# A change to a kernel

A Trainium2 kernel in Tile. Each change is traced through the code before it is run; then its result is given, and at the end why.

## The inputs

From the reference program:

~~~python
D_MODEL = 1024
BATCH = 1
SEQ = 512
DEPTH = 2
GRID_W = 64
CTX_LEN = 256
HEAD_DIM = 64
NA_HEADS = 6
NA_DIM = NA_HEADS * HEAD_DIM
NA_ROWS = 8
NA_COLS = 16
NA_QBLOCK = 16
NA_KSPAN = 32
HG_HEADS = 6
HG_DK = 64
HG_DV = 64
HG_DIM = HG_HEADS * HG_DV
HG_CHUNK = 64
CONV_DIM = 256
CONV_WIDTH = 3
MIX_DIM = NA_DIM + HG_DIM + CONV_DIM
N_EXPERTS = 16
EXPERT_DIM = 512
EC_CAPACITY_FACTOR = 2
ROPE_BASE = 10000.0
NORM_EPS = 1e-6
N_MOD = 6
N_A_LAYERS = DEPTH // 2
N_B_LAYERS = DEPTH - N_A_LAYERS
A_HEADS = D_MODEL // (2 * HEAD_DIM)
A_VDIM = 2 * HEAD_DIM
A_QK_WIDTH = A_HEADS * 2 * HEAD_DIM
A_V_WIDTH = A_HEADS * A_VDIM
B_HEADS = D_MODEL // HEAD_DIM
B_WIDTH = B_HEADS * HEAD_DIM
FFN_HIDDEN = 256 * ((8 * D_MODEL // 3 + 255) // 256)
BLOCK_Q = 128
NUM_BUCKETS = 32
MAX_DISTANCE = 128
N_MOD_2 = 9
EPS = 1e-6
_drawn_inputs = setup_inputs
def setup_inputs(seed=0):
    out = dict(first_inputs(seed))
    for name, value in second_inputs(seed + 1).items():
        if name != "x":
            out[name + "_2"] = value
    return out
def setup_inputs(seed=0):
    import zlib
    import numpy as np
    out = dict(_drawn_inputs(seed))
    spreads = {}
    factors = {'na_q_norm': 8.0,
     'na_k_norm': 8.0,
     'na_rpb': 6.395,
     'hg_norm': 3.269,
     'norm_g_2': 7.381,
     'a_lambda_2': 37.638,
     'a_subln_g_2': 25.517,
     'kv_ada_b_2': 7.976,
     'kv_norm_g_2': 8.0,
     'final_g_2': 8.079}
    for name, (base, spread) in spreads.items():
        noise = np.random.default_rng([zlib.crc32(name.encode()), seed]).standard_normal(out[name].shape)
        drawn = base * np.exp(spread * noise) if base else spread * noise
        out[name] = jnp.asarray(drawn.astype(out[name].dtype))
    for name, factor in factors.items():
        out[name] = (out[name] * factor).astype(out[name].dtype)
    return out
~~~

## The kernel

This version passes the check below. Parts that the changes do not touch are left out, as marked.

~~~python
import math
from contextlib import ExitStack, contextmanager
import numpy as np
import concourse.bass as bass
import concourse.tile as tile
from concourse import mybir
F32 = mybir.dt.float32
F32R = mybir.dt.float32r
I32 = mybir.dt.int32
BF16 = mybir.dt.bfloat16
AF = mybir.ActivationFunctionType
OP = mybir.AluOpType
AX = mybir.AxisListType
D, T, TC, KD = 1024, 512, 256, 8
TA = T + TC
CHUNKS = (8, 7, 7)
NEG = -1.0e30
KSTART = (0, 8, 24, 32)
EPS = 1e-6
LATER = 8000
def vec_layout():
    off, n = {}, 0
# ... lines 23 to 40 left out
VEC, NVEC = vec_layout()
class Slots:
    def __init__(self, pool, bufs):
        self.pool, self.bufs = pool, bufs
    def tile(self, shape, dtype, tag, name=None, bufs=None):
        return self.pool.tile(list(shape), dtype, tag=tag, name=name or tag, bufs=bufs or self.bufs[tag])
class Net:
    def __init__(self, tc, es, a, out):
        self.tc, self.nc, self.a, self.out = tc, tc.nc, a, out
        self.n = 0
        self.background, self.last, self.due = [], None, 0
        self.thread = "f", "small"
        self.cp = es.enter_context(tc.tile_pool(name="cp", bufs=1))
        self.sp = es.enter_context(tc.tile_pool(name="sp", bufs=1))
        self.rp = es.enter_context(tc.tile_pool(name="rp", bufs=2))
        self.wp = es.enter_context(tc.tile_pool(name="wp", bufs=3))
        self.gp = es.enter_context(tc.tile_pool(name="gp", bufs=2))
        self.ap = Slots(es.enter_context(tc.tile_pool(name="ap", bufs=1)), {"h": 16, "c": 24, "x": 8})
    def mark(self, label):
        pass
    @contextmanager
    def phase(self, name, sb, ps):
        with self.tc.tile_pool(name=name, bufs=1, reuse_waits="tile") as s, self.psum(name, ps):
            old, self.tp = getattr(self, "tp", None), Slots(s, sb)
            yield
            self.tp = old
    @contextmanager
    def psum(self, name, ps):
        if not ps:
            yield
            return
        with self.tc.tile_pool(name=name + "ps", bufs=1, space=bass.MemoryType.PSUM, reuse_waits="tile") as p:
            old, self.pp = getattr(self, "pp", None), Slots(p, ps)
            yield
            self.pp = old
    def later(self, by=LATER):
        return self.tc.high_priority(offset=-by)
    def bank(self, tag=None):
        return self.pp.tile([128, 512], F32, tag or self.thread[0])
    @contextmanager
    def on(self, psum, small):
        old, self.thread = self.thread, (psum, small)
        yield
        self.thread = old
    def tmp(self, tag, n=T, dtype=F32, name=None):
        return (self.tp if tag in self.tp.bufs else self.ap).tile([128, n], dtype, tag, name)
    def raw(self, src):
        t = self.rp.tile([128, 2048], F32, tag="raw", name="raw")
        n = src.shape[-1]
        self.nc.sync.dma_start(t[:, :n], src)
        return t[:, :n]
    def const(self, name, shape, src=None):
        t = self.cp.tile(list(shape), F32, name=name)
        if src is not None:
            self.nc.sync.dma_start(t, src)
        return t
    def small(self, w=8):
        tag = self.thread[1]
        return self.sp.tile([128, 16], F32, tag=tag, name=tag, bufs={"small": 20, "hsmall": 10}[tag])[:, :w]
    def vec(self, name, i=0, w=1):
        o, _ = VEC[name]
        return self.vecs[:, o + i:o + i + w]
    def consts(self):
        nc, a = self.nc, self.a
        self.vecs = self.const("vecs", (128, NVEC), a["vecs"])
        self.ident = self.const("ident", (128, 128), a["ident"])
        self.halves = self.const("halves", (128, 2), a["halves"])
        self.ones = self.cp.tile([128, 1], F32, name="ones")
        nc.vector.memset(self.ones, 1.0)
        self.junk = self.cp.tile([128, 512], BF16, name="junk")
        self.mods = {}
    def cond(self, name):
        cb = self.gp.tile([128, D], F32, tag="cb", name="cb", bufs=2)
        src = self.a[name]
        def load():
            self.paced(self.nc.gpsimd.dma_start(cb, bass.AP(tensor=src.tensor, offset=src.offset, ap=[[0, 128], [1, D]])), True)
            self.nc.scalar.activation(cb, cb, AF.Silu)
            yield
        return cb, load()
    def gemv(self, wT, tiles, targets):
        nc = self.nc
        before = None
        for t in list(tiles) + [None]:
            if t is not None:
                g = self.gp.tile([128, D], F32, tag="g", name="g")
                self.paced(nc.gpsimd.dma_start(g, wT[t]), t - tiles[0] < 2)
            if before is not None:
                for cb, dst, bias in targets:
                    at = dst[:, before[1]:before[1] + 1]
                    w = self.junk.shape[-1]
                    part = self.sp.tile([128, 2], F32, tag="part", name="part", bufs=4)
# ... lines 132 to 143 left out
    def paced(self, ins, wait=False):
        if self.last is not None:
            self.tc.add_manual_dep(ins.ins, self.last.ins.name, mybir.DependencyInfo(
                mybir.DependencyClass.Sync if wait else mybir.DependencyClass.NoSync, mybir.DependencyReason.DATA), reason="paced")
    def fill(self, n):
        self.due += n
        while self.due >= 1 and self.background:
            try:
                next(self.background[0])
                self.due -= 1
            except StopIteration:
                self.background.pop(0)
        self.due %= 1
    def drain(self, *jobs):
        while any(j in self.background for j in jobs):
            self.fill(1)
    def first_mods(self):
# ... lines 161 to 166 left out
        for k in range(KD):
            w = self.tmp("slab", 2 * D)
            nc.sync.dma_start(w, self.a["mod0"][k])
            for j in range(4):
# ... lines 171 to 181 left out
    def split(self, src, nk):
        hi, lo = [], []
        for k0 in range(0, nk, 4):
            n = min(4, nk - k0)
            wh = self.wp.tile([128, 4, 128], F32R, tag="wh", name="wh")
            wl = self.wp.tile([128, 4, 128], F32R, tag="wl", name="wl")
            self.split_act(src[:, k0:k0 + n], wh[:, :n], wl[:, :n])
            hi += [wh[:, k] for k in range(n)]
            lo += [wl[:, k] for k in range(n)]
        return hi, lo
    def split_act(self, src, hi, lo):
        self.nc.scalar.activation(hi, src, AF.Copy)
        self.nc.vector.tensor_tensor(lo, src, hi.bitcast(F32), op=OP.subtract)
    def mm3(self, out, w, h, ks, first=True, last=True):
        nc = self.nc
        (wh, wl), (hh, hl) = w, h
        ks = list(ks)
        for k in ks:
            nc.tensor.matmul(out, wh[k], hh[k], start=(first and k == ks[0]), stop=False)
            nc.tensor.matmul(out, wh[k], hl[k], start=False, stop=False)
            self.last = nc.tensor.matmul(out, wl[k], hh[k], start=False, stop=(last and k == ks[-1]))
# ... lines 203 to 215 left out
    def newton(self, y, v):
        nc = self.nc
        w = v.shape[-1]
        nc.vector.tensor_scalar(y.bitcast(I32), v.bitcast(I32), -0.5, 1597463007.0, op0=OP.mult, op1=OP.add)
        t = self.small(w)
        for _ in range(3):
            nc.vector.tensor_mul(t, y, y)
            nc.vector.scalar_tensor_tensor(t, t, -0.5, v, op0=OP.mult, op1=OP.mult)
            nc.vector.scalar_tensor_tensor(y, t, 1.5, y, op0=OP.add, op1=OP.mult)
# ... lines 225 to 238 left out
    def spread(self, y, paced=False):
        nt = y.shape[-1]
        r = self.bank()[:, :nt * 128]
        for i in range(nt):
            t = self.nc.tensor.transpose(r[:, i * 128:(i + 1) * 128], y[:, i:i + 1].to_broadcast([128, 128]), self.ident)
            if paced:
                self.paced(t)
        return r
    def stats(self, x):
        st = {}
        for k in range(KD):
            self.sq_add(st, x[k], k)
        return st
    def normed(self, x, r, A, B, split=True, pool=None, tag=None):
# ... lines 253 to 256 left out
        for k in range(KD):
            if split:
                d = self.tmp("t", n)
                nc.vector.scalar_tensor_tensor(d, x[k], A[:, k:k + 1], r, op0=OP.mult, op1=OP.mult)
                hi, lo = pool.tile([128, n], F32R, tag), pool.tile([128, n], F32R, tag)
# ... lines 262 to 264 left out
            else:
                hi = pool.tile([128, n], F32, tag)
# ... lines 267 to 270 left out
    def mod_scale(self, w, sc):
        t = self.cp.tile([128, KD], F32, name=f"ms{self.n}")
        self.n += 1
        self.nc.vector.scalar_tensor_tensor(t, sc, 1.0, w, op0=OP.add, op1=OP.mult)
        return t
    def residual(self, x, k, p, gate, st):
        self.nc.vector.scalar_tensor_tensor(x[k], p, gate[:, k:k + 1], x[k], op0=OP.mult, op1=OP.add)
        if st is not None:
            self.sq_add(st, x[k], k)
    def transposed(self, dst, src, n, tag=None):
        nc = self.nc
        p = self.bank(tag)
        for j in range(n):
            nc.tensor.transpose(p[:, j * 128:(j + 1) * 128], src[:, j * 128:(j + 1) * 128], self.ident)
        nc.scalar.activation(dst, p[:, :n * 128].rearrange("p (j m) -> p j m", m=128), AF.Copy)
    def split_mix(self, mix):
        hh, hl = [None] * KD, [None] * KD
        for k in range(KD):
            hh[k], hl[k] = self.ap.tile([128, T], F32R, "h"), self.ap.tile([128, T], F32R, "h")
            self.split_act(mix[k], hh[k], hl[k])
        return hh, hl
    def project(self, w, nf, h, evac, ks=range(KD)):
        for f2 in range(nf // 2):
            r = self.raw(w[f2]).rearrange("p (e k m) -> p e k m", e=2, k=8)
            for e in range(2):
                ws = self.split(r[:, e], 8)
                b = self.bank("m")
                self.mm3(b, ws, h, ks)
                evac(2 * f2 + e, b)
                self.fill(self.rate)
                yield
    def mixer_consts(self):
        a = self.a
        for n, shape in (("rot", (128, 128)), ("cos", (128, T)), ("sin", (128, T)), ("namask", (128, 3, 32)),
                         ("finemask", (128, 6, 32))):
            t = self.tp.pool.tile(list(shape), F32, name=n)
            self.nc.sync.dma_start(t, a[n])
            setattr(self, n, t)
    def lower_bounds(self):
        nc = self.nc
        self.lb = {}
        for dr in range(2):
# ... lines 313 to 315 left out
            t = self.cp.tile([128, 16], F32, name=f"lb{dr}")
# ... lines 317 to 326 left out
    def mixers(self, l, h, hc):
# ... lines 328 to 334 left out
        def take(n):
            self.mark(f"w_in{l}")
            with self.later():
                for _ in range(n):
                    next(cols)
        for p in range(3):
            take(5)
            self.mark(f"hgrn{l}{p}")
            with self.on("s", "hsmall"):
                self.hgrn(l, p, hg[p], mix, mixc, need)
            take(3)
# ... lines 346 to 350 left out
    def mix_in(self, l, h, hc, na, hg, cv, mix, mixc, need):
        nc = self.nc
        w = self.a[f"w_in{l}"]
        for f2 in range(15):
            raw = self.raw(w[f2]).rearrange("p (e k m) -> p e k m", e=2, k=8)
            for e in range(2):
                n, p = ORDER[2 * f2 + e]
                ctx = need or n in ("nk", "nv", "hf", "hb", "hi")
                with self.later(-LATER - 400 if l + f2 + e == 0 else -1000):
                    ws = self.split(raw[:, e], 8)
                b, bc = self.bank("m"), self.bank("m")[:, :TC] if ctx else None
                for ks in (range(4), range(4, 8)):
                    for o, v in ((b, h), (bc, hc)):
                        if o is not None:
                            self.mm3(o, ws, v, ks, ks[0] == 0, ks[-1] == 7)
                if n[0] == "n":
                    for key, s in (("l", b), ("c", bc)):
# ... lines 368 to 454 left out
    def na_bias_load(self, l, p):
        nb = self.tp.tile([128, 2, 265], F32, "nb")
        w = self.a[f"rpb{l}"]
        for r in range(8):
            self.nc.sync.dma_start(
                nb[16 * r:16 * r + 16],
                bass.AP(tensor=w.tensor, offset=w.offset + 2 * p * 520 + r * 31, ap=[[1, 16], [520, 2], [1, 265]]))
        return nb
    def na_bias(self, nb, e, v):
        s = nb[:, e, 8 * v:8 * v + 249]
        view = bass.AP(tensor=s.tensor, offset=s.offset + 7 * 31 + 31, ap=[s.ap[0], [-31, 8], [-1, 32]])
        t = self.tp.tile([128, 8, 32], F32, "bias")
        self.nc.vector.tensor_tensor(t, view, self.namask[:, v].unsqueeze(1).to_broadcast([128, 8, 32]), op=OP.add)
        return t
    def na_attention(self, l, p, d, mix, mixc, need):
# ... lines 470 to 474 left out
        m = mix[p] = self.ap.tile([128, T], F32, "x", "mix")
        mv = m.rearrange("p (r j c) -> p j r c", r=8, j=4)
        def scores(j):
            v = (0, 1, 1, 2)[j]
            S = []
# ... lines 480 to 520 left out
    def ctx_attention(self, p, d, mixc):
        nc = self.nc
        P = {}
        m = mixc[p] = self.ap.tile([128, TC], F32, "c", "mixc")
        def scores(i):
            qs = slice(128 * i, 128 * i + 128)
            for e in range(2):
                es = slice(64 * e, 64 * e + 64)
                b = self.bank()[:, :TC]
                nc.tensor.matmul(b, d["nq", "o"][es, qs], d["nk", "o"][es], start=True, stop=True)
                t, sm = self.tmp("ne", TC), self.small(4)
                nc.vector.tensor_reduce(sm[:, 0:1], b, axis=AX.X, op=OP.max, negate=True)
                nc.scalar.activation(t, b, AF.Exp, bias=sm[:, 0:1], accum_out=sm[:, 1:2])
                nc.vector.reciprocal(sm[:, 2:3], sm[:, 1:2])
                nc.vector.tensor_scalar(t, t, sm[:, 2:3], None, op0=OP.mult)
                P[i, e] = t
# ... lines 537 to 554 left out
    def conv(self, l, n, p, b, bc, d, mix, mixc):
        nc = self.nc
        o, _ = VEC[f"conv_w{l}"]
        for key, s in (("l", b), ("c", bc)):
# ... lines 559 to 564 left out
            elif n == "cu":
                z = d[key]
                nc.vector.tensor_mul(z, z, s)
                y = self.ap.tile([128, m], F32, "x" if key == "l" else "c", "mix")
# ... lines 569 to 576 left out
    def hg_gates(self, l, p, S):
# ... lines 578 to 585 left out
        if l:
            for dr in range(2):
                A, C, CA = self.lb[dr]
# ... lines 589 to 591 left out
            for dr in range(2):
                A, C, CA = self.lb[dr]
# ... lines 594 to 603 left out
        if l:
            for dr in range(2):
                C = self.lb[dr][1][:, p:p + 1]
                nc.scalar.activation(ls[:, dr], z[:, dr], AF.Exp, bias=C)
            C = [self.lb[dr][1][:, p:p + 1] for dr in range(2)]
# ... lines 609 to 616 left out
    def hgrn(self, l, p, d, mix, mixc, need):
# ... lines 618 to 620 left out
        m = mix[3 + p] = self.ap.tile([128, T], F32, "x", "mix")
        o = [None, m[:, :256], m[:, 256:]]
        segs, gs = [m], [d["hg"][:, TC:]]
        if need:
            o[0] = mixc[3 + p] = self.ap.tile([128, TC], F32, "c", "mixc")
            segs, gs = [m, o[0]], [d["hg"][:, TC:], d["hg"][:, :TC]]
        dk = self.small(12).rearrange("p (s c) -> p s c", s=2)
        nc.scalar.activation(dk, tot, AF.Exp)
        vt = self.tmp("hvt", TA).rearrange("p (c m) -> p c m", c=6)
        self.transposed(vt[:, :2], d["hi"][:, :TC], 2)
        self.transposed(vt[:, 2:], d["hi"][:, TC:], 4)
        kv = kv.rearrange("p (s c m) -> p s c m", s=2, c=6)
        for g in range(3):
            self.hg_sums(g, S, tot, vt, kv)
        orders = ((0, 1, 2, 3, 4, 5), (1, 0, 5, 4, 3, 2))
        for dr in range(2):
            od = orders[dr]
            for i in range(1, 5):
                nc.vector.scalar_tensor_tensor(kv[:, dr, od[i]], kv[:, dr, od[i - 1]], dk[:, dr, od[i]:od[i] + 1],
                                               kv[:, dr, od[i]], op0=OP.mult, op1=OP.add)
        for g in range(0 if need else 1, 3):
            sl = slice(256 * g, 256 * g + 256)
            qt = self.tmp("t1").rearrange("p (s t) -> p s t", s=2)
            nc.scalar.activation(qt[:, 0], S[:, 1, sl], AF.Exp)
            self.hg_rest(qt[:, 1], tot[:, 1], S[:, 2], g)
            nc.vector.tensor_tensor(qt, qt, q[:, sl].unsqueeze(1).to_broadcast([128, 2, 256]), op=OP.mult)
            sc = self.hg_scores(g, q, S, ks)
            po = self.bank()[:, :256]
            for e in range(2):
                es = slice(64 * e, 64 * e + 64)
                first = True
                for i in range(2):
                    c, cs = 2 * g + i, slice(128 * i, 128 * i + 128)
                    ops = [(vt[:, c, es], sc[:, e, i])]
                    for dr in range(2):
                        if c != orders[dr][0]:
                            before = orders[dr][orders[dr].index(c) - 1]
                            ops.append((kv[es, dr, before], qt[es, dr, cs]))
                    for lhsT, rhs in ops:
                        nc.tensor.matmul(po[es, cs], lhsT, rhs, start=first, stop=False, skip_group_check=True)
                        first = False
            nc.scalar.activation(o[g], po, AF.Copy)
        for s, g, rb in zip(segs, gs, self.head_rstd(segs, 64, "hx")):
            nc.vector.scalar_tensor_tensor(s, s, self.vec(f"hg_norm{l}"), rb, op0=OP.mult, op1=OP.mult)
            nc.vector.tensor_mul(s, s, g)
    def hg_rest(self, dst, tot, c, g):
        for i in range(2):
            n = 2 * g + i
            self.nc.scalar.activation(dst[:, 128 * i:128 * i + 128], c[:, 128 * n:128 * n + 128], AF.Exp, scale=-1.0,
                                      bias=tot[:, n:n + 1])
    def hg_sums(self, g, S, tot, vt, kv):
        nc = self.nc
        sl = slice(256 * g, 256 * g + 256)
        pk = self.bank()
        ke = self.tmp("t1").rearrange("p (s t) -> p s t", s=2)
        self.hg_rest(ke[:, 0], tot[:, 0], S[:, 0], g)
        nc.scalar.activation(ke[:, 1], S[:, 3, sl], AF.Exp)
        for dr in range(2):
            for i in range(2):
                nc.tensor.transpose(pk[:, (2 * dr + i) * 128:(2 * dr + i + 1) * 128], ke[:, dr, i * 128:(i + 1) * 128],
                                    self.ident)
        kt = self.tmp("kt").rearrange("p (c m) -> p c m", c=4)
        nc.scalar.activation(kt, pk.rearrange("p (c m) -> p c m", c=4), AF.Copy)
        pv = self.bank()
        for dr in range(2):
            for i in range(2):
                for e in range(2):
                    es = slice(64 * e, 64 * e + 64)
                    nc.tensor.matmul(pv[es, (2 * dr + i) * 64:(2 * dr + i + 1) * 64], kt[:, 2 * dr + i, es],
                                     vt[:, 2 * g + i, es], start=True, stop=True)
        nc.vector.tensor_copy(kv[:, :, 2 * g:2 * g + 2], pv[:, :256].rearrange("p (s c m) -> p s c m", s=2, c=2))
    def hg_scores(self, g, q, S, ks):
        nc = self.nc
        R = [self.bank()[:, :256].rearrange("p (i m) -> p i m", i=2) for _ in range(2)]
        fine = [self.bank()[:, :384].rearrange("p (i l t) -> p i l t", i=2, t=32) for _ in range(2)]
        g0 = 256 * g
        pairs = [(i, e, slice(64 * e, 64 * e + 64)) for i in range(2) for e in range(2)]
        for lv, b in enumerate((64, 32, 16, 8, 4, 2, 1)):
            x = self.tmp("hx").rearrange("p (s t) -> p s t", s=2)
            at = lambda t, off, step, last=1: bass.AP(tensor=t.tensor, offset=t.offset + off,
                                                      ap=[t.ap[0], [step, 2], [2 * b, 128 // b], [last, b]])
            r = TA + g0 + b
            nc.vector.tensor_tensor(at(x, b, 256), at(S, 3 * TA + g0 + b, -2 * TA), at(S, r + TA, -TA - 1, 0),
                                    op=OP.subtract)
            nc.vector.tensor_tensor(at(x, 0, 256), at(S, r - 1, TA + 1, 0), at(S, g0, 2 * TA), op=OP.subtract)
            nc.scalar.activation(x, x, AF.Exp)
            nc.vector.tensor_mul(x[:, 1], x[:, 1], q[:, g0:g0 + 256])
            for i, e, es in pairs:
                for u in range(0, 128, max(32, min(128, 2 * b))):
                    n = max(32, min(128, 2 * b))
                    us, ws = slice(u, u + n), slice(128 * i + u, 128 * i + u + n)
                    out = R[e][us, i, us] if b >= 32 else fine[e][us, i, lv - 2]
                    nc.tensor.matmul(out, x[es, 0, ws], x[es, 1, ws], start=True, stop=True)
        for i, e, es in pairs:
            for u in range(0, 128, 32):
                ws = slice(g0 + 128 * i + u, g0 + 128 * i + u + 32)
                nc.tensor.matmul(fine[e][u:u + 32, i, 5], ks[es, ws], q[es, ws], start=True, stop=True)
        t = self.tmp("sc").rearrange("p (e i m) -> p e i m", i=2, e=2)
        dg = self.tmp("dg", 128).rearrange("p (e i m) -> p e i m", i=2, e=2)
        for e in range(2):
            nc.scalar.activation(t[:, e], R[e], AF.Copy)
            f = self.tmp("kt", 384).rearrange("p (i l t) -> p i l t", i=2, t=32)
            nc.vector.tensor_tensor(f, fine[e], self.finemask.unsqueeze(1).to_broadcast([128, 2, 6, 32]), op=OP.mult)
            nc.vector.tensor_reduce(dg[:, e], f.rearrange("p i l t -> p i t l"), axis=AX.X, op=OP.add)
        for u in range(0, 128, 32):
            us = slice(u, u + 32)
            nc.vector.tensor_copy(t[us, :, :, us], dg[us])
        return t
    def mix_out(self, l, mix, mixc):
        nc, a = self.nc, self.a
        h = self.split_mix(mix)
        ws = [self.slab(a[f"w_out{l}"][f2]).rearrange("p (e k m) -> p e k m", e=2, k=8) for f2 in range(4)]
        x = self.load_x(a["scratch_x"] if l else a["xT"], T, (0, 1, 2, 3, 4, 6, 7, 5), nc.scalar)
        r = self.route_start(l, x, "lat", 64, a["scratch_h"], "f")
        for f in range(8):
            b = self.bank("m")
            self.mm3(b, self.split(ws[f // 2][:, f % 2], 8), h, (0, 1, 2, 3, 4, 6, 7, 5))
            self.residual(x, f, b, self.mods["lat", l][:, 16:24], r["st"])
            self.route_part(r, f)
        self.route(r)
        if l:
            return x, None, [r]
        cx = self.load_x(a["ctxT"], TC)
        rc = self.route_start(l, cx, "ctx", 32, a["scratch_c"], "r")
        for f in range(8):
            b = self.bank("m")[:, :TC]
            for k in range(8):
                nc.tensor.matmul(b, ws[f // 2][:, f % 2, k], mixc[k], start=(k == 0), stop=(k == 7))
            self.residual(cx, f, b, self.mods["ctx", l][:, 16:24], rc["st"])
            self.route_part(rc, f)
        self.route(rc)
        return x, cx, [r, rc]
    def load_x(self, src, n, ks=range(KD), queue=None):
        out = [None] * KD
        for k in ks:
            out[k] = self.ap.tile([128, n], F32, "x" if n == T else "c")
            (queue or self.nc.sync).dma_start(out[k], src[k])
        return out
    def moe_consts(self):
        a = self.a
        def const(name, shape):
            t = self.tp.pool.tile(list(shape), F32, name=name)
            self.nc.sync.dma_start(t, a[name])
            return t
        self.iota = const("iota", (128, T))
        self.tokens = const("tokens", (128, 4))
        self.slots = {c: const(f"slots{c}", (128, 128)) for c in (64, 32)}
        self.own = {c: const(f"own{c}", (128, 128 // c)) for c in (64, 32)}
    def slab(self, src):
        self.nslab += 1
        if self.nslab % 2:
            return self.raw(src)
        t = self.tmp("raw2", 2048)
        self.nc.sync.dma_start(t, src)
        return t
    def route_start(self, l, x, name, cap, scratch, tag):
        nc = self.nc
        n = x[0].shape[-1]
        m = self.mods[name, l]
        local = lambda nm, shape, dt=F32: self.tp.pool.tile(list(shape), dt, name=f"{nm}{n}")
        A, B = self.mod_scale(self.vec(f"norm2_w{l}", 0, 8), m[:, 32:40]), m[:, 24:32]
        wr, wa = local("wr", (128, 8, 16)), local("wa", (128, 8, 16))
        nc.sync.dma_start(wr, self.a[f"router{l}"])
        nc.vector.tensor_tensor(wa, wr, A.unsqueeze(2).to_broadcast([128, 8, 16]), op=OP.mult)
        p = self.bank(tag)
        for k in range(KD):
            nc.tensor.matmul(p[:, 64:80], B[:, k:k + 1].to_broadcast([128, 128]), wr[:, k],
                             start=(k == 0), stop=False, skip_group_check=True)
        return dict(x=x, gate=m[:, 40:48], cap=cap, scr=scratch, tag=tag, A=A, B=B, wa=wa, p=p, local=local, st={}, out={})
    def route_part(self, r, k):
        nc, x = self.nc, r["x"][k]
        nt = x.shape[-1] // 128
        for i in range(nt):
            nc.tensor.matmul(r["p"][:, i * 16:(i + 1) * 16], x[:, i * 128:(i + 1) * 128], r["wa"][:, k],
                             start=False, stop=(k == KD - 1 and i == nt - 1), skip_group_check=True)
        t = self.tmp("xg", 128 * nt).rearrange("p (i m) -> p i m", m=128)
        self.transposed(t, x, nt, tag=r["tag"])
        nc.sync.dma_start(r["scr"].rearrange("(i p) (k m) -> k p i m", p=128, m=128)[k], t)
    def route(self, r):
        nc = self.nc
        n, cap, p, tag, local = r["x"][0].shape[-1], r["cap"], r["p"], r["tag"], r["local"]
        nt, ne = n // 128, 128 // cap
        y = self.inv_rms(r["st"], tag)
        aux = local("aux", (128, nt, 18))
        nc.vector.tensor_copy(aux[:, :, 0], self.tokens[:, :nt])
        nc.vector.tensor_copy(aux[:, :, 1], y)
        aff = aux[:, :, 2:]
        bw = self.small(16)
        nc.vector.tensor_copy(bw, p[:, 64:80])
        for i in range(nt):
            nc.vector.scalar_tensor_tensor(aff[:, i], p[:, i * 16:(i + 1) * 16], y[:, i:i + 1], bw, op0=OP.mult, op1=OP.add)
        mx, sm = self.small(nt), self.small(nt)
        bc = lambda t: t.unsqueeze(2).to_broadcast([128, nt, 16])
        nc.vector.tensor_reduce(mx, aff, axis=AX.X, op=OP.max)
        nc.vector.tensor_tensor(aff, aff, bc(mx), op=OP.subtract)
        nc.scalar.activation(aff, aff, AF.Exp)
        nc.vector.tensor_reduce(sm, aff, axis=AX.X, op=OP.add)
        nc.vector.reciprocal(mx, sm)
        nc.vector.tensor_tensor(aff, aff, bc(mx), op=OP.mult)
        pt = self.bank(tag)[:16, :n]
        for i in range(nt):
            nc.tensor.transpose(pt[:, i * 128:(i + 1) * 128], aff[:, i], self.ident)
        wk, cum, one = (self.tmp("t" if n == T else "c", n)[:16] for _ in range(3))
        nc.vector.tensor_copy(wk, pt)
        nc.vector.memset(one, 1.0)
        m8 = self.small(8)[:16]
        for _ in range(cap // 8):
            nc.vector.max(m8, wk)
            nc.vector.match_replace(wk, m8, wk, -1.0)
        nc.vector.tensor_scalar(wk, wk, 0.0, None, op0=OP.is_lt)
        nc.vector.tensor_tensor_scan(cum, one, wk, 0.0, OP.mult, OP.add)
        nc.vector.tensor_mul(cum, cum, wk)
        ps = self.bank(tag)
        for i in range(nt):
            nc.tensor.transpose(ps[:, i * 16:(i + 1) * 16], cum[:, i * 128:(i + 1) * 128], self.ident[:16, :16])
        slot = local("slot", (128, nt, 16))
        nc.vector.tensor_copy(slot, ps[:, :16 * nt].rearrange("p (i e) -> p i e", e=16))
        ng = 16 // ne
        idx, got, val = local("idx", (128, ng), I32), local("got", (128, ng, 2)), local("val", (128, ng))
        one = self.slots[cap].rearrange("p (e c) -> p e c", e=ne)
        own = self.own[cap]
        for g in range(ng):
# ... lines 843 to 855 left out
    def gather(self, r, qd):
        cap = r["cap"]
        ng = cap // 32
        units = []
        for g in range(ng):
            gg = qd * ng + g
            t = self.tmp("row", D)
            self.nc.gpsimd.indirect_dma_start(out=t, out_offset=None, in_=r["scr"],
                                              in_offset=bass.IndirectOffsetOnAxis(ap=r["idx"][:, gg:gg + 1], axis=0))
            units.append(dict(r=r, cap=cap, row=t, e0=g * (128 // cap), idf=r["got"][:, gg, 0:1],
                              rstd=r["got"][:, gg, 1:2], val=r["val"][:, gg:gg + 1]))
        return units
    def moe(self, l, sets):
        nc, a = self.nc, self.a
        def turn(units):
            for u in units:
                u["xg"] = []
                A, B = u["r"]["A"], u["r"]["B"]
# ... lines 874 to 890 left out
        def weights(src, pieces=False):
            if not pieces:
                t = self.slab(src)
                return [t[:, e * 512:(e + 1) * 512] for e in range(4)]
            out = []
            for e in range(4):
                out.append(self.ap.tile([128, 512], F32, "h"))
                nc.sync.dma_start(out[e], src[:, e * 512:(e + 1) * 512])
            return out
        def combine(units, last):
            for r in sets:
                n = r["x"][0].shape[-1]
                mine = [u for u in units if u["r"] is r]
                for d in range(KD):
                    b = self.bank()[:, :n]
                    ops = [(u["o"][d // 4][q][:, (d % 4) * 128:(d % 4 + 1) * 128], u["oh"]) for u in mine for q in range(2)]
                    for i, (lhsT, rhs) in enumerate(ops):
                        nc.tensor.matmul(b, lhsT, rhs, start=(i == 0), stop=(i == len(ops) - 1))
                    self.residual(r["x"], d, b, r["gate"], r["out"] if last else None)
# ... lines 910 to 912 left out
        before = None
        for qd in range(4):
# ... lines 915 to 934 left out
            for half in range(2):
# ... lines 936 to 940 left out
                for u, b in zip(units, acc):
                    t = self.tmp("t")
                    nc.scalar.activation(t, b, AF.Copy, scale=u["val"])
                    hi, lo = self.ap.tile([128, T], F32R, "h"), self.ap.tile([128, T], F32R, "h")
# ... lines 945 to 952 left out
    def expert_mm(self, u, out, xg, w, start, stop):
        cap = u["cap"]
        for e in range(128 // cap):
            es = slice(e * cap, (e + 1) * cap)
            self.nc.tensor.matmul(out[es], xg[:, es], w[u["e0"] + e], start=start, stop=stop)
    def ffn(self, i, h, gate, st):
        nc, x = self.nc, self.x
        w_in, w_out = self.a["ffn_in"][i], self.a["ffn_out"][i]
        f0, o0 = 0, 0
        for c, nf in enumerate(CHUNKS):
            hh, hl = [], []
            for f in range(f0, f0 + nf):
                r = self.raw(w_in[f]).rearrange("p (g k m) -> p g k m", g=2, k=8)
                p = []
                for g in range(2):
# ... lines 968 to 979 left out
            for d2 in range(4):
                n = 2 * nf * 128
                r = self.raw(w_out[o0 + d2 * n * 128:o0 + (d2 + 1) * n * 128].rearrange("(p n) -> p n", p=128))
                r = r.rearrange("p (e k m) -> p e k m", e=2, k=nf)
                for e in range(2):
# ... lines 985 to 991 left out
    def half_gate(self, l, j):
        t = self.cp.tile([128, KD], F32, name=f"gt{l}{j}")
        self.nc.vector.tensor_scalar(t, self.mods["ada", l][:, (3 * j + 2) * 8:(3 * j + 3) * 8], 0.5, None, op0=OP.mult)
        return t
    def norm2(self, l, j, r):
        m = self.mods["ada", l]
        sh, sc = m[:, 24 * j:24 * j + 8], m[:, 24 * j + 8:24 * j + 16]
        return self.normed(self.x, r, self.mod_scale(self.vec(f"norm_g{l}{j}", 0, 8), sc), sh)
    @contextmanager
    def ffn_phase(self):
        with self.phase(f"ffn{self.n}", {"t": 4, "acc": 1, "e": 18, "junk": 1}, {"m": 4, "f": 4}):
            old, self.junk = self.junk, self.tmp("junk", D, BF16)
            yield
            self.junk = old
    def block2(self, h):
        nc, x = self.nc, self.x
        self.mark("b2 00")
        with self.ffn_phase():
            st = {}
            with self.later():
                self.toeplitz_rows()
            self.ffn(0, h, self.half_gate(0, 0), st)
# ... lines 1014 to 1016 left out
        self.rate = 0
        with self.phase("diff", {"t": 3, "acc": 1, "qk": 6, "vs": 2, "bias": 2, "e": 6, "w": 2, "o": 2, "oa": 1, "lp": 1,
                                 "mix": 8},
                        {"m": 2, "f": 6}):
# ... lines 1021 to 1024 left out
        with self.tc.tile_pool(name="kvp", bufs=1) as kvp:
            kp = Slots(kvp, {"k": 8})
            with self.ffn_phase():
                self.mark("b2 02")
                st, self.rate = {}, 2
# ... lines 1030 to 1042 left out
            self.mark("forget")
            with self.phase("forget", {"t": 3, "acc": 1, "q": 8, "fk": 3, "e": 4, "w": 3, "mix": 8}, {"m": 2, "f": 6}):
                self.b2_consts()
                st = {}
                self.forgetting(h, k, v, self.mods["ada", 1][:, 40:48], st)
                h = self.norm2(1, 2, self.spread(self.inv_rms(st)))
        self.mark("b2 12")
        with self.ffn_phase():
            st = {}
            self.ffn(3, h, self.half_gate(1, 2), st)
# ... lines 1053 to 1057 left out
    def b2_consts(self):
        self.causal = self.tp.pool.tile([128, T], F32, name="causal")
        self.nc.sync.dma_start(self.causal, self.a["causal"])
# ... lines 1061 to 1073 left out
    def toeplitz(self, h):
        nc, s = self.nc, self.a["scratch_rows"]
        g = self.tmp("vs")
        nc.sync.dma_start(g, bass.AP(tensor=s.tensor, offset=s.offset + h * 640, ap=[[1, 128], [1, T]]))
        t = self.tmp("bias")
        nc.vector.tensor_add(t, g[:, ::-1], self.causal)
        return t
    def diff_consts(self):
# ... lines 1082 to 1091 left out
        nlam = self.cp.tile([128, 1], F32, name="nlam")
        li = 0.8 - 0.6 * math.exp(-0.3 * 0)
        nc.vector.tensor_scalar(nlam, lv[:, 2:3], li, None, op0=OP.subtract)
        g8 = self.cp.tile([128, 1], F32, name="g8")
        nc.vector.tensor_scalar(g8, self.vec("subln"), 1.0 - li, None, op0=OP.mult)
        return nlam, g8
    def diff_attention(self, h, gate, st):
# ... lines 1099 to 1101 left out
        def evac(f, b):
# ... lines 1103 to 1105 left out
            else:
# ... lines 1107 to 1112 left out
                for u in range(2):
                    v = self.ap.tile([128, 2, 128], F32, "c", "vt")
# ... lines 1115 to 1121 left out
        for n in range(len(units) + ahead):
            if n < len(units):
                hd, i = units[n]
                if i == 3:
                    with self.later():
                        for _ in range(3):
                            next(cols)
# ... lines 1129 to 1160 left out
    def diff_values(self, i, w, vt, o):
        nc = self.nc
        wt = self.tmp("w").rearrange("p (j m) -> p j m", j=4)
        self.transposed(wt[:, :i + 1], w, i + 1)
        b = self.bank()
        for j in range(i + 1):
            nc.tensor.matmul(b[:, :128], wt[:, j], vt[j // 2][:, j % 2], start=(j == 0), stop=(j == i))
        nc.scalar.activation(o, b[:, :128], AF.Copy)
# ... lines 1169 to 1185 left out
    def out_project(self, w, mix, gate, st):
        self.mark("o_proj")
        for _ in self.project(w, 8, self.split_mix(mix), lambda f, b: self.residual(self.x, f, b, gate, st)):
            pass
    def shared_kv(self, h, kp):
        nc, a = self.nc, self.a
        fb = self.bank()
        fw = self.raw(a["fgate"]).rearrange("p (k m) -> p k m", k=8)
        w = ([], [])
        for k0 in (0, 4):
            t = [self.wp.tile([128, 4, 128], F32R, tag=n, name=n) for n in ("wh", "wl")]
            for s, ws in zip(t, w):
                nc.vector.memset(s.bitcast(I32), 0)
                ws += [s[:, k] for k in range(4)]
            self.split_act(fw[:, k0:k0 + 4], t[0][:, :, :16], t[1][:, :, :16])
        self.mm3(fb, w, h, range(KD))
# ... lines 1202 to 1209 left out
        self.Fq = self.cp.tile([128, 4, 16], F32, name="Fq")
# ... lines 1211 to 1215 left out
        def evac(f, b):
            if f < 8:
                t = kp.tile([128, T], F32, "k")
# ... lines 1219 to 1227 left out
            for u in range(2):
                v = self.ap.tile([128, 2, 128], F32, "c", "vt")
# ... lines 1230 to 1234 left out
    def forgetting(self, h, k, v, gate, st):
        nc, a, x = self.nc, self.a, self.x
        q = []
        def evac(f, b):
            q.append(self.tmp("q"))
            nc.scalar.activation(q[f], b, AF.Copy, scale=0.125)
        cols = self.project(a["b_q"], 8, h, evac)
        mask = self.causal
        mix, fk, P, po = [], {}, {}, {}
        def scores(p, i):
            n, qs = 128 * (i + 1), slice(128 * i, 128 * (i + 1))
            banks = []
            for e in range(2):
                es = slice(64 * e, 64 * e + 64)
                b = self.bank()
                nc.tensor.matmul(b[:, :n], q[p][es, qs], k[p][es, :n], start=True, stop=True)
                banks.append(b)
            for e, b in enumerate(banks):
                hd = 2 * p + e
                t, sm = self.tmp("e"), self.small(4)
                nc.vector.scalar_tensor_tensor(t[:, :n], fk[p, e][:, :n], self.Fq[:, i, hd:hd + 1], b[:, :n],
                                               op0=OP.subtract, op1=OP.subtract, reverse1=True)
                nc.vector.tensor_tensor_reduce(t[:, :n], t[:, :n], mask[:, 384 - 128 * i:512], 1.0, -3.0e38,
                                               OP.add, OP.max, sm[:, 0:1])
                nc.vector.tensor_scalar(sm[:, 1:2], sm[:, 0:1], -1.0, None, op0=OP.mult)
                nc.scalar.activation(t[:, :n], t[:, :n], AF.Exp, bias=sm[:, 1:2], accum_out=sm[:, 2:3])
                nc.vector.reciprocal(sm[:, 3:4], sm[:, 2:3])
                nc.vector.tensor_scalar(t[:, :n], t[:, :n], sm[:, 3:4], None, op0=OP.mult)
                P[p, i, e] = t
        def values(p, i):
            if i == 3:
                po[p] = self.bank()
            qs = slice(128 * i, 128 * (i + 1))
            pt = []
            for e in range(2):
                t = self.tmp("w").rearrange("p (j m) -> p j m", j=4)
                self.transposed(t[:, :i + 1], P.pop((p, i, e)), i + 1)
                pt.append(t)
            for j in range(i + 1):
                for e in range(2):
                    es = slice(64 * e, 64 * e + 64)
                    nc.tensor.matmul(po[p][es, qs], v[p][j // 2][:, j % 2, es], pt[e][:, j],
                                     start=(i == 3 and j == 0), stop=(i == 0 and j == i), skip_group_check=True)
            if i == 0:
                mix.append(self.tmp("mix"))
                nc.scalar.activation(mix[p], po[p], AF.Copy)
        units = [(p, i) for p in range(8) for i in (3, 2, 1, 0)]
        for n in range(len(units) + 1):
            if n < len(units):
                p, i = units[n]
                if i == 3:
                    with self.later():
                        next(cols)
                    for e in range(2):
                        b = self.bank()
                        for j in range(4):
                            nc.tensor.transpose(b[:, j * 128:(j + 1) * 128],
                                                self.Fq[:, j, 2 * p + e:2 * p + e + 1].to_broadcast([128, 128]), self.ident)
                        fk[p, e] = self.tmp("fk")
                        nc.scalar.activation(fk[p, e], b, AF.Copy)
                scores(p, i)
            if n:
                values(*units[n - 1])
        self.out_project(a["b_o"], mix, gate, st)
    def norm1(self, l, n, x, r):
        m = self.mods[n, l]
        return self.normed(x, r, self.mod_scale(self.vec(f"norm1_w{l}", 0, 8), m[:, 8:16]), m[:, 0:8])
    def run(self):
        nc, a = self.nc, self.a
        for l in range(2):
            for n in ("lat", "ctx"):
                self.mods[n, l] = self.cp.tile([128, 48], F32, name=f"m{n}{l}")
        for key, n in ((("ada", 0), 72), ("kv", 16), (("ada", 1), 72)):
            self.mods[key] = self.cp.tile([128, n], F32, name="m" + "".join(map(str, key)))
        mm = self.mods
        (cb_c, load_c), (cb_ctx, load_ctx) = self.cond("c"), self.cond("c_ctx")
        to = lambda n, l: (cb_c if n == "lat" else cb_ctx, mm[n, l], self.vec(f"b_mod{l}", 0, 48))
        self.mark("start")
        with self.phase("start", {"t": 3, "acc": 1, "accc": 1, "cs": 1, "cv": 1, "row": 1, "slab": 8}, {"m": 3, "f": 5}):
            x, cx = self.load_x(a["xT"], T), self.load_x(a["ctxT"], TC)
            st, stc = self.stats(x), self.stats(cx)
            mods = self.first_mods()
            y = self.inv_rms(st)
            next(mods), next(mods)
            r = self.spread(y, True)
            next(mods)
            y = self.inv_rms(stc, paced=True)
            next(mods)
            rc = self.spread(y, True)
            for _ in mods:
                pass
            h, hc = self.norm1(0, "lat", x, r), self.norm1(0, "ctx", cx, rc)
        jobs = {"rest0": self.gemv(a["modT0"], range(16, 48), [to("lat", 0), to("ctx", 0)]),
                "first1": self.gemv(a["modT1"], range(16), [to("lat", 1), to("ctx", 1)])}
        self.background, self.rate = [load_c, load_ctx, *jobs.values()], 1.5
        for l in range(2):
            if l:
                cb_2, load_2 = self.cond("c_2")
                ada = lambda key, w, b, tiles: self.gemv(a[w], tiles, [(cb_2, mm[key], self.vec(b, 0, a[w].shape[0]))])
                self.rate = 2
                self.background = [self.gemv(a["modT1"], range(16, 48), [to("lat", 1)]), load_2,
                                   ada(("ada", 0), "adaT0", "ada_b0", range(24))]
            with self.phase(f"mix{l}", {"ev": 3, "evc": 3, "nq": 1, "nv": 2, "nvc": 1,
                                        "ne": 4, "nt": 3, "nb": 1, "bias": 2, "hz": 1, "hq": 1, "hg": 1, "hi": 1,
                                        "hvt": 1, "ls": 1, "t1": 2, "hx": 2, "sc": 1, "dg": 1,
                                        "kt": 2}, {"m": 2, "f": 2, "s": 4}):
                mix, mixc = self.mixers(l, h, hc)
                self.drain(*self.background)
            with self.phase(f"moe{l}", {"t": 5, "acc": 1, "accc": 1, "row": 3, "xg": 6, "eh": 3, "one": 3,
                                        "ohf": 3, "ohr": 2, "raw2": 3} if l == 0 else
                            {"t": 5, "acc": 1, "row": 2, "xg": 4, "eh": 2, "one": 2, "ohf": 3, "raw2": 5}, {}):
                self.moe_consts()
                self.nslab = 0
                with self.psum(f"route{l}", {"m": 2, "f": 3, "r": 3}):
                    self.mark(f"mix_out{l}")
                    x, cx, sets = self.mix_out(l, mix, mixc)
                with self.psum(f"quads{l}", {"m": 6, "f": 2}):
                    self.moe(l, sets)
                    if l == 0:
                        for k in range(KD):
                            nc.sync.dma_start(a["scratch_x"][k], x[k])
                        r, rc = (self.spread(self.inv_rms(s["out"])) for s in sets)
                        h, hc = self.norm1(1, "lat", x, r), self.norm1(1, "ctx", cx, rc)
                    else:
                        self.x = x
                        h = self.norm2(0, 0, self.spread(self.inv_rms(sets[0]["out"])))
        self.jobs = {"ada0": ada(("ada", 0), "adaT0", "ada_b0", range(24, 72)),
                     "kv": ada("kv", "kvT", "kv_ada_b", range(16)),
                     "ada1": ada(("ada", 1), "adaT1", "ada_b1", range(72))}
        self.background = list(self.jobs.values())
        self.block2(h)
ORDER = []
for _p in range(3):
    ORDER += [(n, _p) for n in ("hq", "hf", "hb", "hi", "hg", "nq", "nk", "nv")]
ORDER += [(n, _p) for _p in range(2) for n in ("cc", "cu", "cb")]
COLUMN = {"nq": 0, "nk": 3, "nv": 6, "hq": 9, "hf": 12, "hb": 15, "hi": 18, "hg": 21, "cb": 24, "cc": 26, "cu": 28}
def packed_vecs(i):
    v = np.zeros((128, NVEC), np.float32)
    def put(name, arr):
        o, w = VEC[name]
        v[:arr.shape[0], o:o + w] = arr
    cols = lambda u: u.reshape(-1, 128).T
    put("c", cols(i["c"]))
    put("c_ctx", cols(i["c_ctx"]))
    for l in range(2):
        put(f"b_mod{l}", cols(i["b_mod"][l]))
        put(f"ada_b{l}", cols(i["ada_b_2"][l]))
        put(f"norm1_w{l}", cols(i["norm1_w"][l]))
        put(f"norm2_w{l}", cols(i["norm2_w"][l]))
        for j in range(3):
            put(f"norm_g{l}{j}", cols(i["norm_g_2"][l, j]))
        for n in ("na_q_norm", "na_k_norm", "hg_norm"):
            put(f"{n}{l}", np.tile(i[n][l], 2)[:, None])
        put(f"conv_w{l}", cols(i["conv_w"][l].reshape(-1)))
    put("kv_ada_b", cols(i["kv_ada_b_2"]))
    put("kv_norm_g", cols(i["kv_norm_g_2"]))
    put("final_g", cols(i["final_g_2"]))
    put("lb", cols(i["hg_lb_logits"].reshape(-1)))
    put("subln", i["a_subln_g_2"][0][:, None])
    put("fgate_b", i["fgate_b_2"][:, None])
    return v
def tiles2(w):
    n = w.shape[1]
    return np.ascontiguousarray(
        w.reshape(8, 128, n // 256, 2, 128).transpose(2, 1, 3, 0, 4)).reshape(n // 256, 128, 2048)
def shape_consts():
    o = {}
    n = np.arange(640) - 127
    nf = np.maximum(n, 1).astype(np.float32)
    large = 16 + (np.log(nf / np.float32(16)) / math.log(128 / 16) * 16).astype(np.int32)
    bucket = np.where(n < 16, np.maximum(n, 0), np.minimum(large, 31))
    o["buckets"] = (np.arange(32)[:, None] == bucket[None]).astype(np.float32)
    o["halves"] = np.kron(np.eye(2), np.ones((64, 1))).astype(np.float32)
    rot = np.zeros((64, 64), np.float32)
    for u in range(16):
        rot[16 + u, u] = rot[48 + u, 32 + u] = -1.0
        rot[u, 16 + u] = rot[32 + u, 48 + u] = 1.0
    o["rot"] = np.kron(np.eye(2), rot).astype(np.float32)
    t = np.arange(T)
    inv = np.float32(10000.0) ** (-np.arange(16, dtype=np.float32) / np.float32(16))
    ar = (t // 64).astype(np.float32)[:, None] * inv
    ac = (t % 64).astype(np.float32)[:, None] * inv
    ang = np.concatenate([ar, ar, ac, ac], axis=1)
    for nm, f in (("cos", np.cos), ("sin", np.sin)):
        v = f(ang).astype(np.float32).T
        o[nm] = np.concatenate([v, v])
    m = np.zeros((128, 3, 32), np.float32)
    for v, j in enumerate((0, 1, 3)):
        col = 16 * j + np.arange(128) % 16
        ws = np.clip(col - 8, 0, 48)[:, None]
        key = KSTART[j] + np.arange(32)[None]
        m[:, v] = np.where((key >= ws) & (key < ws + 16), 0.0, NEG)
    o["namask"] = m
    s, q = np.arange(32)[:, None], np.arange(32)[None]
    f = np.zeros((32, 6, 32), np.float32)
    for lv, b in enumerate((16, 8, 4, 2, 1)):
        same = s // (2 * b) == q // (2 * b)
        sr, qr = (s // b) % 2 == 1, (q // b) % 2 == 1
        f[:, lv] = same & (sr != qr)
    f[:, 5] = s == q
    o["finemask"] = np.tile(f, (4, 1, 1))
    p = np.arange(128)
    o["iota"] = np.broadcast_to(np.arange(T, dtype=np.float32), (128, T)).copy()
    o["tokens"] = (p[:, None] + 128 * np.arange(4)).astype(np.float32)
    for c in (64, 32):
        o[f"slots{c}"] = np.broadcast_to((p % c + 1).astype(np.float32), (128, 128)).copy()
        o[f"own{c}"] = (p[:, None] // c == np.arange(128 // c)).astype(np.float32)
    rel = np.arange(128)[:, None] + 384 - np.arange(T)[None]
    o["causal"] = np.where(rel >= 0, 0.0, NEG).astype(np.float32)
    return o
SCRATCH = {"scratch_x": (8, 128, T), "scratch_h": (T, D), "scratch_c": (TC, D), "scratch_rows": (8, 640)}
def pack(i):
    c = np.ascontiguousarray
    o = {"vecs": packed_vecs(i), "ident": np.eye(128, dtype=np.float32)}
    for n in ("c", "c_2"):
        o[n] = c(i[n].reshape(-1))
    o["c_ctx"] = c(i["c_ctx"].reshape(-1))
    o["xT"] = c(i["x"][0].T).reshape(8, 128, T)
    o["ctxT"] = c(i["ctx"][0].T).reshape(8, 128, TC)
    order = [COLUMN[n] + p for n, p in ORDER]
    o["mod0"] = c(i["w_mod"][0][:, :2 * D]).reshape(8, 128, 2 * D)
    for l in range(2):
        o[f"modT{l}"] = c(i["w_mod"][l].T).reshape(48, 128, D)
        o[f"w_in{l}"] = tiles2(i["w_in"][l].reshape(D, 30, 128)[:, order].reshape(D, -1))
        o[f"w_out{l}"] = tiles2(i["w_out"][l])
        o[f"router{l}"] = c(i["w_router"][l].reshape(8, 128, 16).transpose(1, 0, 2))
        f = np.zeros((6, 520), np.float32)
# ... lines 1462 to 1485 left out
def kernel(**inputs):
# ... lines 1487 to 1490 left out
    a = {k[3:]: nc.dram_tensor(k, v.shape, F32, kind="ExternalInput").ap() for k, v in arrays.items()}
    a.update({k: nc.dram_tensor(k, s, F32, kind="Internal").ap() for k, s in SCRATCH.items()})
    out = nc.dram_tensor("out", (8, 128, T), F32, kind="ExternalOutput").ap()
    with tile.TileContext(nc) as tc, ExitStack() as es:
        net = Net(tc, es, a, out)
        net.consts()
# ... lines 1497 to 1500 left out
~~~

## The check

Each version is built for the chip and then run in the instruction-level simulator with its race detector on. The run must end, and the outputs must be finite and agree with the reference within bounds. A version can fail by a data race, a semaphore race, a deadlock, NaN or inf, wrong values, a read of memory that it has not written, or a refusal by the build. The simulator fills memory that was never written with NaN and refuses most reads of bytes that still belong to an earlier tile. Tile gives a tile its slot at its first write; tiles of one tag take their slots in the order in which the code first writes them, while other ready work may be reordered; a deadlock over slots is found when the kernel is built.

## Change 1, to the kernel above

~~~diff
--- before.py
+++ after.py
@@ -729,7 +729,7 @@
     def mix_out(self, l, mix, mixc):
         nc, a = self.nc, self.a
         h = self.split_mix(mix)
-        ws = [self.slab(a[f"w_out{l}"][f2]).rearrange("p (e k m) -> p e k m", e=2, k=8) for f2 in range(4)]
+        ws = [(self.raw if f2 < 2 else self.slab)(a[f"w_out{l}"][f2]).rearrange("p (e k m) -> p e k m", e=2, k=8) for f2 in range(4)]
         x = self.load_x(a["scratch_x"] if l else a["xT"], T, (0, 1, 2, 3, 4, 6, 7, 5), nc.scalar)
         r = self.route_start(l, x, "lat", 64, a["scratch_h"], "f")
         for f in range(8):
@@ -1345,7 +1345,7 @@
                             {"t": 5, "acc": 1, "row": 2, "xg": 4, "eh": 2, "one": 2, "ohf": 3, "raw2": 5}, {}):
                 self.moe_consts()
                 self.nslab = 0
-                with self.psum(f"route{l}", {"m": 2, "f": 3, "r": 3}):
+                with self.psum(f"route{l}", {"m": 3, "f": 3, "r": 2}):
                     self.mark(f"mix_out{l}")
                     x, cx, sets = self.mix_out(l, mix, mixc)
                 with self.psum(f"quads{l}", {"m": 6, "f": 2}):
~~~

### Trace

1. The diff, hunk by hunk.
 - `mix_out`: `ws[0]` and `ws[1]` now come from `self.raw`, and `ws[2]` and `ws[3]` from `self.slab`. This touches tag "raw" (pool `rp`, bufs=2), tag "raw2" (bufs 3 for l = 0, 5 for l = 1) and the counter `self.nslab`.
 - `run`, `route{l}`: PSUM tags go from m 2, f 3, r 3 to m 3, f 3, r 2.

2. Banks in total: 3 + 3 + 2 = 8 tiles of `[128, 512]` F32, 2 KiB per partition each. The Trainium skill's PSUM page gives 8 banks of 2 KiB per partition. The phase moe{l} opens with an empty `ps`, so `self.psum` yields without a pool. The sum fits.

3. Is tag "r" able to run on two banks? Only `route_start`, `route_part` and `route` for "ctx" use it. `p = self.bank(tag)` stays live until `route` reads `p[:, i * 16:(i + 1) * 16]`, so one bank cycles. Each `transposed` bank is written by the transposes and read by one `activation`. Later `pt` is read by `nc.vector.tensor_copy(wk, pt)` before `ps` is first written. One spare bank serves those printed uses. The bodies of `inv_rms` and the end of `route` are left out, so their bank use is not settled here.

4. Which slot does each `ws` take? Before the change, with `self.nslab = 0`: f2=0 gives nslab 1, raw; f2=1 gives 2, raw2; f2=2 gives 3, raw; f2=3 gives 4, raw2. That is two raw and two raw2 tiles.
 After it: f2=0 takes raw and f2=1 takes raw, with nslab still 0. f2=2 enters `slab`, nslab becomes 1, `if self.nslab % 2: return self.raw(src)` holds, so it is raw again. f2=3 makes nslab 2, so it is raw2.
 Three raw tiles are therefore taken, and `self.rp = es.enter_context(tc.tile_pool(name="rp", bufs=2))` has two slots.

5. Is the third raw tile merely late, or is it stuck? The DMA into `ws[2]` needs the slot of `ws[0]`, which is freed only after every reader of `ws[0]`.
 In the lat loop the readers are f=0 and f=1, through `self.split(ws[f // 2][:, f % 2], 8)`. They need nothing from `ws[2]`.
 For l = 0, `if l: return x, None, [r]` is not taken. The ctx loop then runs `nc.tensor.matmul(b, ws[f // 2][:, f % 2, k], mixc[k], ...)`, whose f=0 and f=1 read `ws[0]` again. So `ws[0]` is live until ctx f=1.

6. Could the scheduler run ctx f=0 and f=1 early, ahead of lat f=4? Both loops take `self.bank("m")`. Lat f=0..7 are m tiles 1 to 8, and ctx f=0 and f=1 are tiles 9 and 10. Tiles of one tag are first written in code order, so tile 9 is not written before tile 5.
 Tile 5 (lat f=4) is written by `mm3` from `self.split(ws[2][:, 0], 8)`. That reads the third raw tile.
 The chain closes: `ws[2]` DMA waits for the slot of `ws[0]`; that waits for ctx f=1; its m tile 10 comes after m tile 5; tile 5 waits for the `ws[2]` DMA. Three m banks instead of two do not change this, as the order is by tag and not by free banks.

7. Might `ws[2]` take the slot of `ws[1]` instead? Lat f=2 and f=3 read `ws[1]`, and ctx f=2 and f=3 read it too, as m tiles 11 and 12. Both raw slots are held across the whole lat loop, so either choice ends in the same cycle. Tiles left from `mix_in` in "raw" have only earlier readers and cannot provide a third slot.

8. Does layer 1 have the same trouble? There the function returns after `self.route(r)`, so `ws[0]` ends with lat f=1 and `ws[2]` loads before f=4. That layer only waits. The count left for `moe` is 2 instead of 4, the same parity, so its first `slab` still goes to raw.

9. The data would be the same: both routes DMA the same `a[f"w_out{l}"][f2]` into `[128, 2048]` F32, and the `rearrange` is unchanged. No operand changes engine or dtype.

10. Weighing: the slot cycle in `mix_out` for l = 0 holds on every schedule and rests on printed lines. The unseen bank use of `inv_rms` on "r" is at most a second hazard of the same kind, met later. The forecast is that the build finds a deadlock over the slots of tag "raw".

Verdict before the run: it deadlocks (chance of passing: 3 in 100).

### Result

The version deadlocked.

~~~text
DeadlockException: Deadlock detected!
Tile raw_6106 (needed by I-6107, InstDMACopy from kernel.py::90) is waiting for a slot of tag 'raw' (without tag= or offset=, a tile's tag is its name) of pool 'rp' (bufs=2); all of that tag's slots are held by raw_6102, raw_6104.
Tile h_7188 (needed by I-7189, InstDMACopy from kernel.py::898) is waiting for a slot of tag 'h' (without tag= or offset=, a tile's tag is its name) of pool 'ap' (bufs=16); all of that tag's slots are held by h_6070, h_6071, h_6074, h_6075, h_6078, h_6079, h_6082, h_6083, h_6086, h_6087, h_6090, h_6091, h_6094, h_6095, h_6098, h_6099.
Tile raw2_7252 (needed by I-7253, InstDMACopy from kernel.py::774) is waiting for a slot of tag 'raw2' (without tag= or offset=, a tile's tag is its name) of pool 'moe0' (bufs=3); all of that tag's slots are held by raw2_6108, raw2_7148, raw2_7168.
If the tiles on a line above must be live at the same time, raise bufs= for their tag or give some of them another tag.
  line 1494, in kernel: with tile.TileContext(nc) as tc, ExitStack() as es:
~~~

## Trying a fix

Steps 4 to 6 found it: `raw_6106` is `ws[2]`, and `raw_6102` and `raw_6104` are `ws[0]` and `ws[1]`, filling bufs=2. The `h_7188` and `raw2_7252` lines follow from it. `ws[2]` and `ws[3]` must both take "raw2".

~~~diff
--- before.py
+++ after.py
@@ -730,5 +730,5 @@
         nc, a = self.nc, self.a
         h = self.split_mix(mix)
-        ws = [(self.raw if f2 < 2 else self.slab)(a[f"w_out{l}"][f2]).rearrange("p (e k m) -> p e k m", e=2, k=8) for f2 in range(4)]
+        ws = [(self.raw if f2 < 2 else self.slab2)(a[f"w_out{l}"][f2]).rearrange("p (e k m) -> p e k m", e=2, k=8) for f2 in range(4)]
         x = self.load_x(a["scratch_x"] if l else a["xT"], T, (0, 1, 2, 3, 4, 6, 7, 5), nc.scalar)
         r = self.route_start(l, x, "lat", 64, a["scratch_h"], "f")
@@ -771,4 +771,6 @@
         if self.nslab % 2:
             return self.raw(src)
+        return self.slab2(src)
+    def slab2(self, src):
         t = self.tmp("raw2", 2048)
         self.nc.sync.dma_start(t, src)
~~~

Two "raw" and two "raw2" tiles are held, as before the change, within bufs 2 and 3 (5 in layer 1). `nslab` stays 0, even as before, so `moe` keeps its alternation; its loads only wait for earlier ctx readers. PSUM stays at eight banks. The left-out bank use of `inv_rms` and `route` on the two "r" banks is the remaining risk, likely small. Chance of passing: 88 in 100.

The patched version passed the check.

The run confirms the cure, and that two "r" banks serve, left-out lines included, in the simulator; the patched version was not run on a chip. In layer 0 one raw2 slot is left for `moe` until ctx f=5. In the forecast, "its loads only wait for earlier ctx readers" is too narrow: later slabs also wait for `moe`'s own readers, and layer 1 has no ctx loop, so there the first ones wait for lat readers. "Must both take" is too strict: by the count of tiles, a third buffer in `rp` would also break the cycle, though its space is uncounted and it was not run.

## Why change 1 failed

The deciding rule is the one stated for Tile in the check: a tile gets its slot at its first write, and tiles of one tag are first written in code order. A slot is free again only after its tile's last reader. Before the change, the alternation in `slab` protected these lines: it gave two tiles to each tag, so no `w_out` load had to wait for another's readers.

On a chip. The build stops while the instructions are being ordered, so no program exists and nothing reaches a chip.

The trace in hindsight. Steps 4 to 6 decided it: the count per tag, the readers in the ctx loop and the order of the m tiles.

Step 8 holds on parity: 2 and 4 are both even, and the patched version leaves the count at 0, which is even too.

The result settles step 7: no older raw tile provides a third slot. Step 3's doubt about tag "r" rested on the left-out `inv_rms` and the end of `route`. The patched version keeps m 3, f 3, r 2 and passes, so that doubt is settled as well.

To carry over. When a change moves tiles from one pool tag to another, count the tiles of each tag that are live together, up to the last loop that reads them, against that tag's bufs. Where the count is larger, ask whether some held tile's last reader can run before the waiting tile is written. If so, as in layer 1, the load only waits; if every such reader depends on the waiting tile, as in layer 0, the build deadlocks.
